# A change to a kernel

A Trainium2 kernel in raw Bass. Each change is traced through the code before it is run; then its result is given, and at the end why.

## The inputs

From the reference program:

~~~python
D_MODEL = 1024
BATCH = 1
SEQ = 256
DEPTH = 2
GRID_W = 64
CTX_LEN = 256
HEAD_DIM = 64
N_SLOTS = D_MODEL // HEAD_DIM
CONV_CH = D_MODEL // 2
CONV_W = 3
NA_HEADS = N_SLOTS // 2
NA_ROWS = 8
NA_COLS = 16
SWA_HEADS = N_SLOTS // 2
SWA_KV_HEADS = max(1, SWA_HEADS // 4)
SWA_WINDOW = 128
BLOCK = 128
DIFF_HEADS = N_SLOTS // 4
D_FF = 256 * math.ceil(8 * D_MODEL / 3 / 256)
N_EXPERTS = 8
TOP_K = 2
D_FF_EXPERT = D_FF // 2
ROPE_THETA = 10000.0
EPS = 1e-6
NEG = -1e30
N_EVEN = (DEPTH + 1) // 2
N_ODD = DEPTH // 2
NA_W = NA_HEADS * HEAD_DIM
EV_Q = 3 * CONV_CH + NA_W
EV_KV = 2 * NA_W
EV_OUT = CONV_CH + NA_W
C_Q = SWA_HEADS * HEAD_DIM
C_KV = SWA_KV_HEADS * HEAD_DIM
D_QK = DIFF_HEADS * 2 * HEAD_DIM
D_V = DIFF_HEADS * 2 * HEAD_DIM
OD_Q = C_Q + D_QK
OD_KV = 2 * C_KV + D_QK + D_V
OD_OUT = C_Q + D_V
DEPTH_2 = 1
A_HEAD_DIM = 64
A_HEADS_PER_GROUP = 4
A_GROUPS = ((128, 1), (512, 4), (2048, 16))
A_HEADS = A_HEADS_PER_GROUP * len(A_GROUPS)
B_HEADS = 8
B_NOPE = 64
def setup_inputs(seed=0):
    out = dict(first_inputs(seed))
    for name, value in second_inputs(seed + 1).items():
        if name != "x":
            out[name + "_2"] = value
    return out
def setup_inputs(seed=0):
    import zlib
    import numpy as np
    out = dict(_drawn_inputs(seed))
    spreads = {}
    factors = {'ev_q_g': 8.0,
     'ev_k_g': 8.0,
     'ev_rpb': 8.0,
     'od_cq_g': 8.0,
     'od_ck_g': 8.0,
     'od_sink': 8.0,
     'od_dq_g': 8.0,
     'od_dk_g': 5.448,
     'od_lam_q1': 3.032,
     'od_lam_k2': 5.406,
     'b_gate_2': 8.0,
     'mla_q_norm_2': 3.251,
     'od_subln_g': 3.112}
    for name, (base, spread) in spreads.items():
        noise = np.random.default_rng([zlib.crc32(name.encode()), seed]).standard_normal(out[name].shape)
        drawn = base * np.exp(spread * noise) if base else spread * noise
        out[name] = jnp.asarray(drawn.astype(out[name].dtype))
    for name, factor in factors.items():
        out[name] = (out[name] * factor).astype(out[name].dtype)
    return out
~~~

## The kernel

This version passes the check below. Parts that the changes do not touch are left out, as marked.

~~~python
import itertools
import math
from collections import Counter
from contextlib import ExitStack
import numpy as np
import concourse.bass as bass
from concourse import mybir
F32 = mybir.dt.float32
R32 = mybir.dt.float32r
U32 = mybir.dt.uint32
I32 = mybir.dt.int32
ALU = mybir.AluOpType
ACT = mybir.ActivationFunctionType
AX = mybir.AxisListType
D = 1024
# ... lines 16 to 18 left out
KT = D // 128
# ... lines 20 to 46 left out
VROW = {name: sum(n for _, n in VECTORS[:i]) for i, (name, _) in enumerate(VECTORS)}
ODD_ROWS = ("od_cq_g", "od_ck_g", "od_dq_g", "od_dk_g", "od_lam_q1", "od_lam_k1", "od_lam_q2", "od_lam_k2", "od_sink",
            "od_subln_g")
NODD = sum(SHAPES[name][1] for name in ODD_ROWS)
# ... lines 51 to 97 left out
    def then_inc(self, sem, n):
        return self
# ... lines 100 to 109 left out
JOINT = {
    "norm_v": ("nms", "xn_v", "ntm_v", "ntm_k", "nlo", "gain", "mms", "mxl", "mx_v"),
    "norm_a": ("nsq", "xn_a", "ntm_a", "nhi", "msq", "mxn", "mxh", "mx_a", "r0", "upon"),
    "root": ("nrs", "hrs", "lrs", "mrs", "prs"),
    "head_v": ("hrd", "hms", "hn", "qg", "qlo", "ocos", "orot", "olo", "dv_v", "v_v"),
    "head_a": ("hsq", "qhi", "ohi", "cv2", "dv_a", "v_a"),
    "conv_v": ("cu", "cw", "cv", "clo"), "conv_a": ("cg", "chi"),
    "att_v": ("neg", "pmix", "ptc_v", "fw", "fy", "flo"), "att_a": ("exp", "ptc_a", "fwe", "ocp", "fhi"),
# ... lines 118 to 124 stand in the diff
    "post_v": ("pms", "post", "pyo", "r2"),
    "turn": ("gt", "nt", "ht", "mt", "mqt"), "route": ("router", "rank", "shift"), "slot_in": ("gp", "gx", "scat"),
    "mods": ("mod", "spread"),
}
# ... lines 129 to 131 left out
        self.at, self.now, self.sems, self.counting, self.by = {}, Counter(), {}, True, {}
        self.repeat = False
    def did(self, name, *key, by=1):
        sem = SEM_OF.get(name, name)
        self.now[sem] += by
        if self.counting and not self.repeat:
            assert (name, *key) not in self.at, (name, key)
            assert self.by.setdefault(sem, self.engine) == self.engine, (name, sem)
            self.at[name, *key] = sem, self.now[sem]
        assert self.at[name, *key] == (sem, self.now[sem]), (name, key)
        return self.sems.get(sem), by
# ... lines 143 to 145 left out
class Due:
    def __init__(self, book, past=()):
        self.book, self.past = book, dict(past)
    def __call__(self, *events):
# ... lines 150 to 152 left out
        for event in events:
            sem, at = self.book.at[event]
            if self.past.get(sem, 0) < at:
                self.past[sem] = out[sem] = at
        return [(self.book.sems[sem], at) for sem, at in out.items()]
    def inner(self):
        return Due(self.book, self.past)
class Weight:
    def __init__(self, name, shape, at=None, turned=False):
        self.name, self.at, self.turned = name, [(0, n) for n in shape] if at is None else at, turned
    def __getitem__(self, idx):
# ... lines 164 to 176 left out
        return Weight(self.name, None, out, self.turned)
    def columns(self, *spans):
        return Weight(self.name, None, [*self.at[:-1], spans], self.turned)
# ... lines 180 to 183 left out
    def of(self, arrays):
# ... lines 185 to 187 left out
        at = [p for p in self.at if not (isinstance(p, tuple) and isinstance(p[0], tuple))]
        x = x[tuple(slice(*p) if isinstance(p, tuple) else p for p in at)]
        x = x.T if self.turned else x
        k, n = x.shape[0] // 128, x.shape[1]
        return x.reshape(k, 128, n).transpose(1, 0, 2).reshape(-1)
class Packed:
    def __init__(self):
        self.start, self.size, self.blocks = {}, Counter(), {}
    def place(self, w):
        key = w.key()
        if key not in self.start:
            n = 1
            for p in w.at:
                if isinstance(p, tuple):
                    n *= sum(b - a for a, b in (p if isinstance(p[0], tuple) else (p,)))
# ... lines 203 to 219 left out
def _build(nc, ctx, I, cst_d, scr_d, out_d, packed):
    W = {name: Weight(name, SHAPES[name]) for name in WEIGHTS}
    book = Book()
    did = book.did
# ... lines 224 to 242 left out
    H = E0(4 * D)
    h_t = [H[:, t * D:(t + 1) * D] for t in range(4)]
# ... lines 245 to 247 left out
    GBC, SM = E0(2048), E0(384)
# ... lines 249 to 287 left out
    YNT = [tuple(v3(cols(f"turned{t}_{i}_", B0 + 1024 * (t + 1) + 512 * i, 512, R32), 4) for i in range(2)) for t in range(3)]
# ... lines 289 to 321 left out
    Po = A3.some(4, 512) + [h_t[t][:, o:o + 512] for t in (2, 3) for o in (0, 512)]
    PTo, YNo = A3.some(2, 512), A3.some(2, 512)
    M = Region("moe", WORK)
# ... lines 325 to 330 left out
    MACC = M.some(2, 1024)
    M0 = M.col
    XSm = h_t[2:4]
# ... lines 334 to 337 left out
    XG = v3((cols("pair_hi", NCORE + 2 * D, 2048, R32), M(2048, R32)), KT)
# ... lines 339 to 347 left out
    PG, BG = S(1024), GBC
    GA = S.some(2, 2048)
    QA, KA, VA = v3(S(1536), 6), v3(S(1536), 6), v3(S(1536), 2)
    QZ = [H[:, 2 * D:2 * D + 1536], QA.rearrange("p c t -> p (c t)")]
# ... lines 352 to 411 left out
    MODS = [(0, 0, sh1, 0), (0, 1, sc1, 0), (0, 2, GBC, 2), (0, 3, sh2, 0), (0, 4, sc2, 0), (0, 5, GBC, 2),
            (1, 0, sh1b, 0), (1, 1, sc1b, 0), (1, 3, sh2b, 0), (1, 4, sc2b, 0),
            (1, 2, GBC[:, 0:D], 1), (1, 5, GBC[:, D:2 * D], 1)]
    def spr(p):
        if p < 2:
            return [("spr", p, hf) for hf in range(2)]
        return [("sprb" if MODS[p][3] else "spr", p)]
# ... lines 419 to 462 left out
    ODD_UNITS = [("cq", 0), ("cq", 1), *[("ckv", t) for t in range(4)], *PAIRS[0:6]]
# ... lines 464 to 472 left out
    def piece_free(r, p, kb):
        i = (r * 4 + p) * 4 + kb - 2
        return [("xgl", i // 16, i // 4 % 4, i % 4)] if i >= 0 else []
# ... lines 476 to 495 left out
    def next_tiles(at, *events):
# ... lines 497 to 499 left out
        while at["tile"] < len(TILES):
            i, t = at["tile"], TILES[at["tile"]]
            past = n if at.get("idle") and all(in_use[event] == n for event in events) else min(n - 1, busy)
            if t.gate != at["gate"] or t.slot not in at["slots"] or i >= n + at["ahead"] or (not t.sums and t.prev is not None and t.prev >= past):
# ... lines 504 to 510 left out
    def again(e, at, taken, body, finish=lambda: None):
        outer, before = at["due"], Counter(book.now)
# ... lines 513 to 517 left out
        after = Counter(book.now)
        book.now, book.repeat = Counter(before), True
        with e.Else():
            at.update(due=outer.inner(), gate="")
# ... lines 522 to 529 left out
    def summed_up():
        return [("acc", 1, 7, t, half) for t in range(2) for half in range(2)]
    def normed(N, p, k):
        return [(f, N, p, k if k < 2 else k - k % 2) for f in ("nhi", "nlo")]
    def h_done(stage, t):
# ... lines 535 to 537 left out
            return [("post", stage, t, half) for half in range(2)]
        if stage == "moe":
            return [("acc", 0, 7, t, half) for half in range(2)]
        return [("res", stage, half, t) for half in range(2)]
    class Unit:
        def __init__(self, qk, v, group, cols, first, last, n, pre, sink=None, diff=False, skew=False):
            self.qk, self.v, self.group, self.cols, self.first, self.last = qk, v, group, cols, first, last
            self.n, self.pre, self.sink, self.diff, self.skew = n, pre, sink, diff, skew
            self.total = sum(k[1] for k in qk[0][1])
    class Heads:
        def __init__(self, units, lag, p, pt, fin):
            self.units, self.lag, self.p, self.pt, self.fin = units, lag, p, pt, fin
            self.slot_of, self.held, self.sums, self.gates, self.ring, self.filled = {}, {}, {}, {}, "5", [16] * 40
            self.begun, self.turns, self.late = 16, {}, None
            c = 0
            for i, u in enumerate(units):
                for x in range(len(u.qk)):
# ... lines 555 to 557 left out
            self.order = [(i, x) for i, u in enumerate(units) for x in range(len(u.qk))]
# ... lines 559 to 562 left out
        def P(self, i, x):
            return self.p[self.slot_of[i, x]][:, 0:self.units[i].total]
        def PT(self, i):
            return self.pt[i % len(self.pt)][:, 0:self.units[i].total]
    HEADS = {}
# ... lines 568 to 572 left out
    def turned(st, i):
        return ("ptc_a" if by_scalar(st, i) else "ptc_v", st, i)
# ... lines 575 to 580 left out
    def l0_units():
        out = []
        for t in range(4):
            for h in range(8):
# ... lines 585 to 592 left out
                pre = [(f, "q", t, o) for f in ("qhi", "qlo")]
                for j in ((0, 1, 2, 3) if t < 2 else (2, 3)):
                    pre += [("qhi", "k", j, o), ("qlo", "k", j, o)]
                pre += [("brev",), ("rcol",)] if t < 2 else []
                pre += [("v_a" if j % 2 else "v_v", "l0", j) for j in range(4)]
                out.append(Unit([(q, keys)], v, t, slice(h * 64, (h + 1) * 64), h == 0, h == 7, t * 8 + h, pre,
# ... lines 599 to 602 left out
    def l1_units():
        out = []
        kv = [(f, "ck", t) for t in range(4) for f in ("ohi", "olo")] + [("cv2", t) for t in range(4)]
        for t in range(2):
            for h in range(8):
# ... lines 608 to 611 left out
                pre = kv + [(f, "cq", t, o) for f in ("ohi", "olo")]
                out.append(Unit([(q, keys)], v, t, slice(h * 64, (h + 1) * 64), h == 0, h == 7, [t * 8 + h], pre,
                                sink=SNK[:, h:h + 1]))
        for t in range(2):
            for h in range(4):
                qk = []
                for i in range(2):
                    r = slice(i * 64, i * 64 + 64)
                    qk.append((sub(DQ3, r, h, slice(t * 128, (t + 1) * 128)),
                               [(sub(DK3, r, h, slice(0, 512)), 512, None)]))
                v = [DV[:, j, h * 128:(h + 1) * 128] for j in range(4)]
                n = 16 + t * 8 + h * 2
                pre = [(f, *key) for f in ("ohi", "olo") for key in PAIRS[0:6] if key[1] == h // 2]
                pre += [("dv_a" if p else "dv_v", h // 2, p) for p in range(2)]
                out.append(Unit(qk, v, 2 + t, slice(h * 128, (h + 1) * 128), h == 0, h == 3, [n, n + 1], pre,
                                diff=True))
        return out
    HEADS["a1"] = Heads(l1_units(), 3, Po, PTo,
                        {**{t: (YNo[t], 4, CQY[t], 0) for t in range(2)},
                         **{2 + t: (YNo[t], 4, DQ3, t * 128) for t in range(2)}})
    def dil_units():
        out = []
        pre = [("sqk_a" if t else "sqk_v", n, t) for n in range(4) for t in range(2)]
        pre += [("sv_a" if t else "sv_v", n, t) for n in (4, 5) for t in range(2)]
        for t in range(2):
            for h in range(12):
# ... lines 638 to 642 left out
                out.append(Unit([(q, keys)], v, (t, g // 2), slice(at, at + 64), h in (0, 8), h == 11, [t * 12 + h], pre))
        return out
    HEADS["a2"] = Heads(dil_units(), 3, Ps, PTs, {(t, 1): (YA[t], 2, OAT, t * 128) for t in range(2)})
    def mla_units():
        out = []
        pre = [("mq_a" if hb else "mq_v", w, t, hb) for w in ("q", "k") for t in range(2) for hb in range(2)]
        pre += [("mv", t, hb) for t in range(2) for hb in range(2)]
        for t in range(2):
            for h in range(8):
# ... lines 652 to 654 left out
                out.append(Unit([(q, keys)], v, t, slice(h * 64, (h + 1) * 64), h == 0, h == 7, [t * 8 + h], pre))
        return out
    HEADS["a3"] = Heads(mla_units(), 3, Ps, PTs, {t: (YBs[t], 4, OBT, t * 128) for t in range(2)})
    over = {
        "a0": dict(fresh=[("qhi", "k", 3, 1), ("qlo", "k", 3, 1)], masks=[], out_free=[]),
        "a1": dict(fresh=[("xn_v", "o", 2), ("xn_a", "o", 3), ("res", ("ff2", 1), 1, 3)], masks=[("l1",)], out_free=[]),
# ... lines 661 to 663 left out
    for st, w in over.items():
        HEADS[st].fresh, HEADS[st].masks, HEADS[st].out_free = w["fresh"], w["masks"], w["out_free"]
# ... lines 666 to 670 left out
    HEADS["a0"].ring = HEADS["a1"].ring = HEADS["a2"].ring = "4"
    HEADS["a1"].gates = {14: 10, 18: 11}
# ... lines 673 to 680 left out
    CONV_AT = {f: FILLED.index(min(x for x in FILLED if x >= 8 * n + 8)) if n > 2 else -2 for n, f in enumerate(FEATS)}
    HEADS["a0"].filled, HEADS["a0"].begun = FILLED, 24
    HEADS["a2"].filled = [min(64, 18 + 2 * i) for i in range(40)]
    GATE_AT = {(n, t): HEADS["a2"].filled.index(16 * n + 12 + 4 * t) if n else -2 for n in range(4) for t in range(2)}
# ... lines 685 to 691 stand in the diff
    Q_AT = {2: 8, 3: 16}
    HEADS["a0"].turns = {i: [(("q", t), XQL[t], ("hn", "q", t), "st"[t % 2 == 0])] for t, i in Q_AT.items()}
    def pair_out(x, hf, p):
        return x[:, 2 * hf:2 * hf + 2, p * 256:p * 256 + 256].rearrange("p c (t n) -> p t c n", t=2)
    def tensor_program(e):
        due = Due(book)
        state = dict(tile=0, due=due, gate="", sums=iter(()), loads=None, adds=None)
# ... lines 699 to 717 left out
        def sums(p, jj):
            l, part = MODS[p][:2]
            o = part * D + jj * 256
# ... lines 721 to 879 left out
        def paired():
# ... lines 881 to 898 left out
            for half in range(2):
# ... lines 900 to 902 left out
                for t in range(2):
                    for k in range(4):
                        for s, n in state["due"](*fin_done("a1", t)):
# ... lines 906 to 915 left out
        def mod_product(p, hf, kh, ring="m"):
            l, part = MODS[p][:2]
            at = part * D + hf * 512
# ... lines 919 to 939 left out
        def norm_turn(N, p, ring="6"):
            w = NORM[N]
            if "raw" in w:
                for k0 in range(0, KT, 2):
                    take(ring, "nt", N, p, k0)
                for t in range(2):
                    for k in range(KT):
# ... lines 947 to 950 left out
                        m = tr(bank("nt", N, p, k - k % 2)[:, o:o + 128], h_t[t][:, k * 128:(k + 1) * 128])
# ... lines 952 to 971 left out
        def attend(st, fill=()):
            A = HEADS[st]
            for i in A.steps():
                for p, jj in A.sums.get(i, ()):
                    sums(p, jj)
                if A.has(i):
                    u = A.units[i]
                    for s, n in state["due"](*u.pre):
                        e.wait_ge(s, n)
                    for x, (q, keys) in enumerate(u.qk):
                        b = take(A.ring, "score", st, i, x)
                        at = u.total
# ... lines 984 to 1002 left out
                advance(fill, A.filled[i] - (A.filled[i - 1] if i else A.begun))
# ... lines 1004 to 1006 left out
                if A.has(j):
# ... lines 1008 to 1011 left out
                    for c in range(A.units[j].total // 128):
                        m = tr(b[:, c * 128:(c + 1) * 128], p[:, c * 128:(c + 1) * 128])
                    m.then_inc(*done("turn", st, j))
                j = i - A.lag - 1
                if A.has(j):
                    u = A.units[j]
                    if u.first:
                        take("o", "o", st, u.group)
                    for s, n in state["due"](turned(st, j)):
                        e.wait_ge(s, n)
                    pt, last = A.PT(j), u.total // 128 - 1
                    for c in range(last + 1):
                        m = e.matmul(bank("o", st, u.group)[:, u.cols], pt[:, c * 128:(c + 1) * 128], u.v[c],
                                     start=c == 0, stop=c == last)
                    m.then_inc(*done("pv", st, j))
                j = i - A.lag - 3
                if A.has(j) and A.units[j].last and A.units[j].group != A.late:
# ... lines 1029 to 1058 left out
        state.update(sums=iter(SUMS[0:2]), loads=(0, 1), adds=(2,))
# ... lines 1060 to 1072 left out
        state.update(loads=None, adds=None)
# ... lines 1074 to 1096 left out
        for blk in range(2):
            bs = slice(blk * 1408, (blk + 1) * 1408)
            if blk == 0:
                feat_halves([(("ff1", 0, 0), W["ffn_w1"][0][:, bs], 0), (("ff3", 0, 0), W["ffn_w3"][0][:, bs], 0)], AT4f, 2,
                            lambda half, k: normed("f", half, k), "7", lambda: norm_turn("f", 1, "y"))
                if book.counting:
                    open_slots.extend((slot_f, slot_g))
                    lent.update({s: [("prod", "o", 0, 1, 3), ("res", ("o", 0), 1, 3)] for s in (slot_f, slot_g)})
                    state.update(loads=(0, 1, slot_f), adds=(2, slot_g))
# ... lines 1106 to 1109 left out
            if blk and book.counting:
                state.update(loads=(0, 1, 2, slot_f, slot_g))
# ... lines 1112 to 1121 left out
        state.update(loads=None, adds=None)
# ... lines 1123 to 1131 left out
        advance(fill, HEADS["a1"].begun - 16)
        for t in range(4):
            head_turn(("ck", t), XR[(2 + t) % 4][:, 128:384], 2, [("orot", "ck", t)], "x")
        attend("a1", fill)
        for half in range(2):
            tile, hi, lo = use(W["od_w_out"][0][512:1024, half * 512:half * 512 + 512], 4, 512)
            for t in range(2):
                for k in range(4):
                    for s, n in due(*fin_done("a1", 2 + t)):
# ... lines 1141 to 1148 left out
        def state_turned(t, half):
            for s, n in due(h_done(("o", 1), t)[half]):
                e.wait_ge(s, n)
            for k in range(half * 4, half * 4 + 4):
                o = k % 2 * 256 + t * 128
                m = tr(bank("mt", k - k % 2)[:, o:o + 128], h_t[t][:, k * 128:(k + 1) * 128])
# ... lines 1155 to 1184 left out
        def gather(r, p):
            b = take("8", "gp", r, p)
            for o in range(2):
                for t in range(2):
                    for s, n in state["due"](("hot", r, 2 * p + o, t)):
# ... lines 1190 to 1206 left out
        def hidden(r, ex, c):
            f0, fw = CH[c]
            bs = {nm: take("8", "h" + nm, r, ex, c) for nm in ("1", "3")}
            for k0 in (0, 4):
                for nm in ("1", "3"):
                    if book.counting and (r, ex, c, k0, nm) == (0, 0, 0, 4, "3"):
                        open_slots.extend(slot_m)
                        lent.update({s: [("prod", "o", 1, 1, 1), ("res", ("o", 1), 1, 1)] for s in slot_m})
                    tile, hi, lo = use(W["moe_w" + nm][0, ex, k0 * 128:(k0 + 4) * 128, f0:f0 + fw], 4, fw,
                                       "again" if r else "")
                    for k in range(k0, k0 + 4):
                        for s, n in state["due"](("xgh", r, ex // 2, k // 2), ("xgl", r, ex // 2, k // 2)):
# ... lines 1219 to 1222 left out
                    m.then_inc(*done("hid", r, ex, c, k0, nm))
                    consumed(tile, "hid", r, ex, c, k0, nm)
        def turn_hidden(r, ex, c):
            n = CH[c][1] // 128
            b = take("8", "hturn", r, ex, c)
            for s, n_ in state["due"](("hmul", r, ex, c)):
# ... lines 1229 to 1232 left out
        def scatter(r, ex):
            pt = PTm[ex // 2 % 2][:, ex % 2 * 256:ex % 2 * 256 + 256]
            for t in range(2):
                for half in range(2):
                    hs = slice(half * 512, half * 512 + 512)
                    b = take("8", "scat", r, ex, t, half)
                    for s, n in state["due"](("pt", r, ex // 2), ("yph", r, ex, half), ("ypl", r, ex, half)):
                        e.wait_ge(s, n)
                    e.matmul(b, pt[:, t * 128:(t + 1) * 128], YP[1][:, hs], start=True, stop=False)
                    m = e.matmul(b, pt[:, t * 128:(t + 1) * 128], YP[0][:, hs], start=False, stop=True)
                    m.then_inc(*done("scat", r, ex, t, half))
        def experts(r):
            gather(r, 0)
            for ex in range(8):
# ... lines 1247 to 1254 left out
                for k0 in range(0, 11, 2):
                    m_ = min(2, 11 - k0)
                    tile, hi, lo = use(W["moe_w2"][0, ex, k0 * 128:(k0 + m_) * 128, :], m_, D, "again" if r else "")
                    for k in range(k0, k0 + m_):
                        for s, n in state["due"](("hth", r, ex, k // 4), ("htl", r, ex, k // 4)):
# ... lines 1260 to 1277 left out
        def last_scattered():
            if not book.repeat:
                return scatter(0, 7)
            past = dict(turn_of), dict(holder)
            for d, x in ((turn_of, rings), (holder, held)):
                d.clear()
                d.update(x)
            scatter(0, 7)
            for d, x in zip((turn_of, holder), past):
                d.clear()
                d.update(x)
# ... lines 1289 to 1339 left out
        for nm, x, k_, st in (("a", OAT, 2, "a2"), ("b", OBT, 4, "a3")):
# ... lines 1341 to 1346 left out
        for half in range(2):
# ... lines 1348 to 1372 left out
        for t, half in yb:
# ... lines 1374 to 1382 left out
    def scalar_program(e):
        at = dict(tile=0, due=Due(book), gate="", ahead=2, slots={0, 1, 2, *slot_e})
        def due(*events):
            return at["due"](*events)
        def feed(*events):
            for i, t in next_tiles(at, *events):
                if t.sums:
                    continue
                for s, n in due((f"raw{t.slot}", i)):
                    e.wait_ge(s, n)
                e.activation(t.hi(), t.raw(), ACT.Copy).then_inc(*did("hi", i))
        def norm_square(N, t):
# ... lines 1395 to 1397 left out
            e.activation(w["xs"][t], h_t[t], ACT.Square, accum_out=SS[:, t:t + 1]).then_inc(*did("nsq", N, t))
        def norm_scale(N, t):
            for s, n in due(("nrs", N, t)):
                e.wait_ge(s, n)
            e.activation(NORM[N]["xs"][t], h_t[t], ACT.Copy, scale=SS[:, t:t + 1]).then_inc(*did("xn_a", N, t))
# ... lines 1403 to 1451 left out
        def attend(st, fill=None):
# ... lines 1453 to 1455 left out
            for i in A.steps():
# ... lines 1457 to 1488 left out
                if A.has(j) and A.units[j].last:
# ... lines 1490 to 1501 left out
                    if st == "a1" and not u.diff:
# ... lines 1503 to 1520 left out
        e.dma_start(VT[:, 0:sum(n for _, n in VECTORS)], I["vectors"]).then_inc(*did("vt", by=16))
        for t in range(4):
            e.dma_start(h_t[t], xs_d[t]).then_inc(*did("d_xc" if t > 1 else "d_x", t % 2, by=16))
# ... lines 1524 to 1541 left out
        for v, x in enumerate((I["c"], I["c_ctx"].rearrange("(o n) -> o n", o=1))):
            e.dma_start(CB[:, v * D:(v + 1) * D], x.broadcast_to([128, D])).then_inc(
# ... lines 1544 to 1633 left out
        at["slots"].update((slot_f, slot_g))
# ... lines 1635 to 1669 left out
        def paired(i):
            for key in PAIRS:
# ... lines 1672 to 1674 left out
                if i == PAIR_AT[key] + 1 and kind == "dv" and p:
# ... lines 1676 to 1678 left out
                    e.activation(DV[:, 2:4, hf * 256:hf * 256 + 256], v3(bank("od", *key), 2), ACT.Copy).then_inc(*did("dv_a", hf, p))
                    empties(("od", *key), ("dv_a", hf, p))
# ... lines 1681 to 1708 left out
        attend("a1", paired)
# ... lines 1710 to 1712 left out
        def state_square(t, *past):
            for s, n in due(*h_done(("o", 1), t), *past):
                e.wait_ge(s, n)
            e.activation(XSm[t], h_t[t], ACT.Square, accum_out=SS[:, t:t + 1]).then_inc(*did("msq", t))
# ... lines 1717 to 1724 left out
        def state_scaled(t):
            for s, n in due(("mrs", t)):
                e.wait_ge(s, n)
            e.activation(XSm[t], h_t[t], ACT.Copy, scale=SS[:, t:t + 1]).then_inc(*did("mxn", t))
            high("mxh", (t,), XSP[t][0], XSm[t], ("mxn", t))
        for s, n in due(("rw",), ("score", "a1", len(HEADS["a1"].units) - 1, 1)):
# ... lines 1731 to 1745 left out
        at["slots"].update(slot_m)
        at.update(ahead=3, idle=True)
        feed(("rank",))
        at.update(ahead=2, idle=False)
        def gathered(r, p):
# ... lines 1751 to 1753 left out
            e.activation(PTm[p % 2], bank("gp", r, p), ACT.Copy).then_inc(*did("pt", r, p))
            empties(("gp", r, p), ("pt", r, p))
            for kb in (1, 0, 2, 3):
                feed(("gx", r, p, kb))
                if kb % 2:
# ... lines 1759 to 1764 left out
                    m.then_inc(*did("gxt_a", r, p, kb))
                    empties(("gx", r, p, kb), ("gxt_a", r, p, kb))
# ... lines 1767 to 1770 left out
        def piece_hi(r, p, kb):
            high("xgh", (r, p, kb), XG[0][:, kb * 2:kb * 2 + 2, :], v3(TMG[kb % 2], 2),
                 (("gxt_a" if kb % 2 else "gxt_v"), r, p, kb), *xg_free(r, 2 * p, "hid", 2, 4, "3"))
        def silu(r, ex, c):
            fw = CH[c][1]
            feed(("hid", r, ex, c, 4, "3"))
            for s, n in due(("hid", r, ex, c, 4, "1"), *hd_free(r, ex, c, "hmul")):
                e.wait_ge(s, n)
            e.activation(SILm[(3 * ex + c) % 2][:, 0:fw], bank("h1", r, ex, c)[:, 0:fw],
                         ACT.Silu).then_inc(*did("hsil", r, ex, c))
            empties(("h1", r, ex, c), ("hsil", r, ex, c))
        def turned_hi(r, ex, c):
            fw = CH[c][1]
            feed(("hturn", r, ex, c))
            high("hth", (r, ex, c), HT[0][:, c * 4:c * 4 + fw // 128, :], v3(bank("hturn", r, ex, c)[:, 0:fw], fw // 128),
                 ("hturn", r, ex, c), *xg_free(r, ex, "y", 10))
        def experts(r):
            gathered(r, 0)
            for ex in range(8):
# ... lines 1790 to 1795 left out
                turned_hi(r, ex, 0)
                silu(r, ex, 2)
                turned_hi(r, ex, 1)
                feed(("y", r, ex, 2))
                turned_hi(r, ex, 2)
# ... lines 1801 to 1806 stand in the diff
            for half in range(2):
                high("yph", (r, ex, half), YP[0][:, half * 512:half * 512 + 512], bank("y", r, ex, half),
                     *([("yg", r, ex, half)] if r or ex > 5 else [("y", r, ex, 10)]), *xg_free(r, ex, "scat", 1, 1))
        experts(0)
        def once_more(r):
# ... lines 1812 to 1822 left out
        e.dma_start(BG, I["b_gate_2"].rearrange("(o n) -> o n", o=1).broadcast_to([128, 2 * D])).then_inc(
            *did("bg", "row", by=16))
        e.dma_start(PG, I["norm_mix_post_2"].rearrange("(o n) -> o n", o=1).broadcast_to([128, D])).then_inc(
# ... lines 1826 to 1916 left out
        def post_square(name, half, t, b, junk, c, prod, *past):
            feed(prod)
            for s, n in due(prod, *past, *([("r2", t)] if name == "mlp" else [])):
# ... lines 1920 to 1934 left out
        e.dma_start(PG2, I["norm_mlp_post_2"].rearrange("(o n) -> o n", o=1).broadcast_to([128, D])).then_inc(
# ... lines 1936 to 1947 left out
        past = []
        for t in range(2):
            for half in range(2):
                post_square("mlp", half, t, bank("mlp2", t, half), JK, 16, ("prod", "mlp2", t, half), *past)
                past = [("psq", "mlp", half, t)]
    def vector_program(e):
        at = dict(tile=0, due=Due(book), gate="", chain=0, ahead=2, sums=0, slots={0, 1, 2, *slot_e}, begun=None, owed=[])
        def due(*events):
            return at["due"](*events)
# ... lines 1957 to 1961 left out
        def feed(*events):
            n = max([place[event] for event in events], default=0)
            for i, t in next_tiles(at, *events):
                if t.sums:
                    at["owed"].append(i)
                    continue
                while at["owed"] and held_by(at["owed"][0]) <= loaded().index(i):
                    add(9)
                for s, m in due(("hi", i)):
                    e.wait_ge(s, m)
                e.tensor_tensor(t.lo(), t.raw(), t.hi().bitcast(F32), ALU.subtract).then_inc(*did("lo", i))
            while at["sums"] and at["owed"] and at["owed"][0] < n:
                add(at["sums"])
# ... lines 1975 to 1988 left out
        def summed(i, t):
# ... lines 1990 to 1994 left out
            for c in range(2):
                for s, n in due(raw_of(i, c)):
                    e.wait_ge(s, n)
                for v in range(nv):
# ... lines 1999 to 2001 left out
                    m = e.scalar_tensor_tensor(out=junk, in0=slot_raw[t.slot][:, c * 1024:c * 1024 + 1024], scalar=1.0,
                                               in1=CB[:, v * D:(v + 1) * D], op0=ALU.mult, op1=ALU.mult, accum_out=x)
# ... lines 2004 to 2021 left out
            e.tensor_tensor(x, x, b3, ALU.add).then_inc(*did("gsum" if gate else "spr", p))
# ... lines 2023 to 2043 left out
        def norm_mean(N, t):
            means("nms", (N, t), SS[:, t:t + 1], D, ("nsq", N, t))
        def norm_even(N, t):
            if t % 2 == 0:
                for s, n in due(("nrs", N, t), ("nsq", N, t)):
                    e.wait_ge(s, n)
                e.tensor_scalar(NORM[N]["xs"][t], h_t[t], SS[:, t:t + 1], None, ALU.mult).then_inc(*did("xn_v", N, t))
# ... lines 2051 to 2089 left out
        def gain(name, sc, v, *ps):
            added(max(ps))
            s3 = sc.rearrange("p (k v) -> p k v", v=2)[:, :, v]
            for s, n in due(("vt",), *[x for p in ps for x in spr(p)]):
# ... lines 2094 to 2102 left out
        def spread(p, hf):
            for s, n in due(("spread", p, hf)):
                e.wait_ge(s, n)
            e.tensor_copy(MODS[p][2][:, hf * 8:hf * 8 + 8], bank("spread", p, hf)[:, 0:8]).then_inc(*did("spr", p, hf))
# ... lines 2107 to 2208 left out
        def attend(st, fill=None, between=None):
# ... lines 2210 to 2212 left out
            for i in A.steps():
# ... lines 2214 to 2218 left out
                if A.has(i):
                    u = A.units[i]
                    for x, (_, keys) in enumerate(u.qk):
# ... lines 2222 to 2234 left out
                        if u.sink is not None:
                            e.tensor_reduce(neg, b[:, 0:u.total], AX.X, ALU.max).then_inc(*link())
# ... lines 2237 to 2279 left out
                if A.has(j) and not by_scalar(st, j):
# ... lines 2281 to 2283 left out
                    e.tensor_copy(A.PT(j), bank("turn", st, j)[:, 0:A.units[j].total]).then_inc(*did("ptc_v", st, j))
# ... lines 2285 to 2427 left out
        at.update(sums=4, ahead=2)
        out_lo("a0", 3)
        for half in range(2):
# ... lines 2431 to 2471 left out
        for blk in range(2):
# ... lines 2473 to 2488 left out
            for half in range(2):
# ... lines 2490 to 2493 left out
                for t in range(4):
# ... lines 2495 to 2498 left out
                    gated(("ff2", blk), half, t, bank("ff2", blk, half, t),
                          GBC[:, (t // 2) * D + half * 512:(t // 2) * D + half * 512 + 512], TMPf[t],
                          ("prod", "ff2", blk, half, t), *spr(5), *before)
# ... lines 2502 to 2516 left out
        def odd_scale(*key):
            w_, nh, c, (xn, _, _) = odd_unit(*key)
            past = [("orot", *turned_kind(*ODD_UNITS[c - 2]))] if c > 1 else [*normed_lo("o", 1)]
            head_scale(key, bank("od", *key)[:, 0:w_], nh, 64, SSN[c % 8], xn, ("prod", "od", *key), *past)
# ... lines 2521 to 2525 left out
        def odd_cosine(*key):
# ... lines 2527 to 2530 left out
            past = [("ht", *turned_kind(*ODD_UNITS[c - 4]))] if c > 3 else []
            for s, n in due(("hn", *key), ("tab",), *past):
# ... lines 2533 to 2567 left out
        def paired(i):
            for key in PAIRS:
# ... lines 2570 to 2573 left out
                if i == PAIR_AT[key] + 1 and kind == "dv" and not p:
# ... lines 2575 to 2577 left out
                    e.tensor_copy(DV[:, 0:2, hf * 256:hf * 256 + 256], v3(bank("od", *key), 2)).then_inc(*did("dv_v", hf, p))
                    empties(("od", *key), ("dv_v", hf, p))
# ... lines 2580 to 2629 left out
        attend("a1", paired, paired_scale)
        for half in range(2):
# ... lines 2632 to 2635 left out
            for t in range(2):
                if not half:
                    feed(("prod", "o", 1, half, t))
                gated(("o", 1), half, t, bank("o", 1, half, t), GBC[:, half * 512:half * 512 + 512],
                      HEADS["a1"].p[half * 2 + t], ("prod", "o", 1, half, t), *spr(10))
                empties(("o", 1, half, t), ("rt", ("o", 1), half, t))
        for t, k0 in ((0, 0), (1, 4)):
# ... lines 2643 to 2649 left out
            means("mms", (t,), SS[:, t:t + 1], D, ("msq", t))
# ... lines 2651 to 2713 left out
        at["slots"].update(slot_m)
        def onehots(r, exs, first=False):
# ... lines 2716 to 2719 left out
            for ex in exs:
                for t in range(2):
# ... lines 2722 to 2725 left out
                    e.tensor_scalar(PM[t][:, ex, :], iota, src[:, c:c + 1], SELM[:, c:c + 1], ALU.is_equal,
                                    ALU.mult).then_inc(*did("hot", r, ex, t))
        def split_more(n, *events):
            at["ahead"], at["idle"], usual = n, True, at["ahead"]
            feed(*events)
            at.update(ahead=usual, idle=False)
        def gathered(r, p):
# ... lines 2733 to 2735 left out
            for kb in (0, 2):
# ... lines 2737 to 2743 left out
                m.then_inc(*did("gxt_v", r, p, kb))
                empties(("gx", r, p, kb), ("gxt_v", r, p, kb))
                if (r, p, kb) == (0, 0, 0):
                    split_more(3, ("gx", r, p, kb))
                for piece in (0,) if kb == 0 else (1, 2, 3):
                    pair = slice(piece * 2, piece * 2 + 2)
                    low("xgl", (r, p, piece), XG[1][:, pair, :], v3(TMG[piece % 2], 2), XG[0][:, pair, :],
                        ("xgh", r, p, piece))
        def hidden(r, ex, c):
            i, fw = (3 * ex + c) % 2, CH[c][1]
            feed(("hid", r, ex, c, 4, "3"))
            for s, n in due(("hsil", r, ex, c), ("hid", r, ex, c, 4, "3"), *hd_free(r, ex, c, "hturn")):
                e.wait_ge(s, n)
            e.tensor_tensor(HDm[i][:, 0:fw], SILm[i][:, 0:fw], bank("h3", r, ex, c)[:, 0:fw],
                            ALU.mult).then_inc(*did("hmul", r, ex, c))
            empties(("h3", r, ex, c), ("hmul", r, ex, c))
        def turned_lo(r, ex, c):
# ... lines 2761 to 2763 left out
            low("htl", (r, ex, c), HT[1][:, k, :], v3(bank("hturn", r, ex, c)[:, 0:fw], fw // 128), HT[0][:, k, :],
                ("hth", r, ex, c))
            empties(("hturn", r, ex, c), ("htl", r, ex, c))
        def scattered(r, ex):
            for t in range(2):
                for half in range(2):
                    feed(("scat", r, ex, t, half))
# ... lines 2771 to 2777 stand in the diff
                        e.wait_ge(s, n)
                    if (r, ex) == (0, 0):
                        m = e.tensor_scalar(dst, b, g, None, ALU.mult)
                    else:
                        m = e.scalar_tensor_tensor(out=dst, in0=b, scalar=g, in1=dst, op0=ALU.mult, op1=ALU.add)
                    m.then_inc(*did("acc", r, ex, t, half))
                    empties(("scat", r, ex, t, half), ("acc", r, ex, t, half))
        def experts(r):
# ... lines 2786 to 2789 left out
            for ex in range(8):
                hidden(r, ex, 0)
                if ex == 0:
                    onehots(r, (2, 3))
                if ex:
                    scattered(r, ex - 1)
                hidden(r, ex, 1)
# ... lines 2797 to 2805 stand in the diff
                feed(("y", r, ex, 2))
                turned_lo(r, ex, 2)
                if ex % 2 and ex < 7:
                    gathered(r, (ex + 1) // 2)
                feed(("y", r, ex, 10))
                if r or ex < 7:
# ... lines 2812 to 2817 stand in the diff
                    e.wait_ge(s, n)
                yb = bank("y", r, ex, half)
                e.tensor_tensor(yb, yb, GBC[:, D + half * 512:D + half * 512 + 512], ALU.mult).then_inc(*did("yg", r, ex, half))
            for half in range(2):
                hs = slice(half * 512, half * 512 + 512)
                low("ypl", (r, ex, half), YP[1][:, hs], bank("y", r, ex, half), YP[0][:, hs], ("yph", r, ex, half))
                empties(("y", r, ex, half), ("ypl", r, ex, half))
# ... lines 2825 to 2895 left out
        for g in range(2):
# ... lines 2897 to 2901 left out
            for t in range(2):
# ... lines 2903 to 2909 left out
                past = ("latl", 0, 0) if c == 11 else ("ht", "s", (c - 3) // 2, (c - 3) % 2)
                for s, n in due(("lrs", g, t), past):
# ... lines 2912 to 2996 left out
        def post_scaled(name, half, t, bk, yo, gn, *events):
            hs = slice(half * 512, half * 512 + 512)
# ... lines 2999 to 3001 left out
            if name == "mlp":
                m = e.scalar_tensor_tensor(out=yo[:, hs], in0=bank(*bk), scalar=SS[:, 24 + t:25 + t], in1=gn[:, hs],
                                           op0=ALU.mult, op1=ALU.mult)
            else:
                m = e.tensor_tensor(yo[:, hs], bank(*bk), gn[:, hs], ALU.mult)
            m.then_inc(*did("pyo", name, half, t))
            empties(bk, ("pyo", name, half, t))
        def post(name, t, c, bk, yo, gn):
# ... lines 3010 to 3013 left out
            means("pms", (name, t), m, D, ("v", at["chain"]))
            post_scaled(name, 1, t, bk, yo, gn)
            for half in range(2):
                hs = slice(half * 512, half * 512 + 512)
                for s, n in due(("prs", name, t), ("pyo", name, half, t)):
                    e.wait_ge(s, n)
                e.scalar_tensor_tensor(out=h_t[t][:, hs], in0=yo[:, hs], scalar=m, in1=h_t[t][:, hs], op0=ALU.mult,
# ... lines 3021 to 3052 left out
    def packed_rows(t, at=0, n=None):
        w_ = t.k * t.n
        return bass.AP(tensor=I[t.src.name].tensor, offset=packed.place(t.src) + at, ap=[[w_, 128], [1, n or w_]])
    def gpsimd_program(e):
        at = dict(due=Due(book))
        due = at["due"]
# ... lines 3059 to 3067 left out
        def bias(p, hf):
# ... lines 3069 to 3072 left out
            o = part * D + hf * 512
            e.dma_start(GROW[i][4:5, :], I["ada_b"][l:l + 1, o:o + 512]).then_inc(*did(f"bias{i}", p, hf, by=16))
        def gate_rows(p, *sums):
            n_ = MODS[p][3]
            rows = scr_d["gates"][p, 0:n_ * D]
# ... lines 3078 to 3083 left out
            e.dma_start(MODS[p][2], rows.rearrange("(o n) -> o n", o=1).broadcast_to([128, n_ * D])).then_inc(
# ... lines 3085 to 3093 left out
        def residual(stage, half, t, tmp):
            dst = h_t[t][:, half * 512:half * 512 + 512]
# ... lines 3096 to 3124 left out
        for half in range(2):
# ... lines 3126 to 3168 left out
        for s, n in due(("turn", "a1", len(HEADS["a1"].units) - 1), *spr(8)):
            e.wait_ge(s, n)
        e.tensor_copy(v3(XSm[1], KT), sh2b.rearrange("p (k v) -> p k v", v=2)[:, :, 0:1].broadcast_to([128, KT, 128])).then_inc(
            *did("shb"))
        for half in range(2):
            for t in range(2):
# ... lines 3175 to 3190 stand in the diff
            e.wait_ge(s, n)
        e.memset(QZ[0], 0.0)
        e.memset(QZ[1], 0.0).then_inc(*did("qz"))
        for g in range(2):
# ... lines 3195 to 3207 left out
    def sync_program(e):
        at = dict(tile=0, due=Due(book), gate="")
# ... lines 3210 to 3231 left out
        for t in range(2):
            for half in range(2):
                hs = slice(half * 512, half * 512 + 512)
                for s, n in at["due"](("post", "mlp", t, half)):
                    e.wait_ge(s, n)
                e.dma_start(out_d[0, t * 128:(t + 1) * 128, hs], h_t[t][:, hs]).then_inc(*did("out", t, half, by=16))
# ... lines 3238 to 3266 left out
def kernel(**inputs):
# ... lines 3268 to 3283 left out
    scr_d = {"bias": nc.dram_tensor("bias_scratch", (120, 128), F32, kind="Internal").ap(),
             "gates": nc.dram_tensor("gate_scratch", (12, 2 * D), F32, kind="Internal").ap()}
    out_d = nc.dram_tensor("out_0", (1, 256, D), F32, kind="ExternalOutput").ap()
# ... lines 3287 to 3291 left out
~~~

## The check

Each version is built for the chip and then run in the instruction-level simulator with its race detector on. The run must end, and the outputs must be finite and agree with the reference within bounds. A version can fail by a data race, a semaphore race, a deadlock, NaN or inf, wrong values, a read of memory that it has not written, or a refusal by the build. The simulator fills memory that was never written with NaN and refuses most reads of bytes that still belong to an earlier tile. The race detector takes semaphore waits and drains, with what follows from them, as order. Queue order serves between TensorE's matmuls and transposes, except in the row-tile case below; on another engine it does not order a compute instruction's write after an earlier compute instruction's read, whatever the distance. It also counts as data races, when nothing orders them, two engines on one PSUM bank and 32-partition quadrant, reads included; two matmuls from different row tiles of one tiling mode into one bank and quadrant; and two Pool instructions in which different Q7 cores both read or both write the same 16 partitions, the cores being counted from each operand's start partition. A wait on an engine's compute instruction covers its earlier compute instructions. Most reads of SBUF or PSUM bytes last written under another tensor's name are refused, padding included.

## Change 1, to the kernel above

~~~diff
--- before.py
+++ after.py
@@ -118,7 +118,7 @@
     "mod_v": ("grow", "spr", "stq_lo", "msum", "gsum", "gcp"), "mod_a": ("silu", "stq_hi", "cb"),
     "ff_v": ("fth", "fhl", "rt", "tsq", "thl"), "ff_a": ("fsil", "fhh", "trl", "thh"),
     "lam_v": ("tab", "lam_s", "lam_u"), "route_v": ("mdf", "sel", "mcnt", "gts"),
-    "moe_v": ("hot", "gxt_v", "xgl", "hmul", "htl", "yg", "acc", "ypl"), "moe_a": ("pt", "gxt_a", "xgh", "hsil", "hth", "yph"),
+    "moe_v": ("hot", "gxt_v", "xgl", "hmul", "htl", "yg", "acc", "hgate", "hpre", "ypl"), "moe_a": ("pt", "gxt_a", "xgh", "hsil", "hth", "yph"),
     "mix_v": ("srot", "sqk_v", "sv_v", "kps", "lms", "latn", "latc", "latl", "kper", "gcopy"),
     "mix_a": ("sx", "sqk_a", "sv_a", "lsq", "lath", "gsig"),
     "mla_v": ("mk", "mv", "mrot", "mq_v", "mwo", "mixed", "mixl"), "mla_a": ("mqc", "mq_a", "mixh"),
@@ -685,7 +685,8 @@
     def settled(i, lag):
         return not any(i - lag < CONV_AT[f] <= i for f in FEATS[1::2])
     HEADS["a1"].begun = 32
-    HEADS["a1"].filled = [min(160, 40 + 8 * i) + min(max(2 * (i - 23), 0), 8) + min(max(4 * (i - 27), 0), 8) for i in range(40)]
+    SPREAD = [36, 40, 44, 48, 53, 58, 64, 69, 74, 80, 85, 90, 96]
+    HEADS["a1"].filled = [(SPREAD[i] if i < 13 else min(160, 96 + 8 * (i - 12))) + min(max(2 * (i - 23), 0), 8) + min(max(4 * (i - 27), 0), 8) for i in range(40)]
     PAIR_AT = {key: HEADS["a1"].filled.index(16 * n + 16) if n > 1 else n - 2 for n, key in enumerate(PAIRS)}
     for n, key in enumerate(PAIRS[0:6]):
         HEADS["a1"].turns[PAIR_AT[key] + 3] = [(key, XR[(n + 2) % 4], ("orot", *key), "4")]
@@ -1801,6 +1802,10 @@
                 if ex % 2 and ex < 7:
                     gathered(r, (ex + 1) // 2)
                 feed(("y", r, ex, 10))
+                if (r, ex) == (0, 6):
+                    at.update(ahead=3, idle=True)
+                    feed(("y", r, ex, 10))
+                    at.update(ahead=2, idle=False)
                 if r or ex < 7:
                     output_hi(r, ex)
         def output_hi(r, ex):
@@ -2771,7 +2776,7 @@
                     b, dst = bank("scat", r, ex, t, half), MACC[t][:, half * 512:half * 512 + 512]
                     g = GATE[:, t * 8 + ex:t * 8 + ex + 1]
                     past = [("acc", r, ex - 1, t, half)] if ex else [("acc", 0, 7, t, half)] if r else []
-                    past = past + ([("hpre", t, half)] if (r, ex) == (0, 6) else [])
+                    past = past + ([("hpre", t, half)] if (r, ex) == (0, 6 + t) else [])
                     if r or ex > 5:
                         dst = h_t[t][:, half * 512:half * 512 + 512]
                     for s, n in due(("scat", r, ex, t, half), ("sel",), ("gts",), *past):
@@ -2797,9 +2802,13 @@
                 if not r and ex == 1:
                     at["taken"] = ask(e, at)
                 turned_lo(r, ex, 0)
+                if (r, ex) in ((0, 6), (0, 7)):
+                    sum_gated(ex - 6, 0)
                 if ex == 0:
                     onehots(r, (4, 5, 6, 7))
                 hidden(r, ex, 2)
+                if (r, ex) in ((0, 6), (0, 7)):
+                    sum_gated(ex - 6, 1)
                 if (r, ex) == (0, 0):
                     choice_gates()
                 turned_lo(r, ex, 1)
@@ -2812,6 +2821,14 @@
                     output_lo(r, ex)
             if r:
                 scattered(r, 7)
+        def sum_gated(t, half):
+            hs, gs = (slice(o + half * 512, o + half * 512 + 512) for o in (0, D))
+            for s, n in due(("acc", 0, 5, t, half), *spr(11)):
+                e.wait_ge(s, n)
+            e.tensor_tensor(MACC[t][:, hs], MACC[t][:, hs], GBC[:, gs], ALU.mult).then_inc(*did("hgate", t, half))
+            for s, n in due(("hgate", t, half), *([("acc", 0, 6, t, half)] if t else [])):
+                e.wait_ge(s, n)
+            e.tensor_tensor(h_t[t][:, hs], h_t[t][:, hs], MACC[t][:, hs], ALU.add).then_inc(*did("hpre", t, half))
         def output_lo(r, ex):
             for half in range(2) if r or ex > 5 else ():
                 for s, n in due(("y", r, ex, 10), *spr(11)):
@@ -3175,16 +3192,6 @@
                 residual(("o", 1), half, t, HEADS["a1"].p[half * 2 + t])
         for t in range(2):
             rsqrt("mrs", (t,), SS[:, t:t + 1], ("mms", t))
-        for t in range(2):
-            for half in range(2):
-                hs, gs = (slice(o + half * 512, o + half * 512 + 512) for o in (0, D))
-                pace = [("acc", 0, 5, 1, 1), ("hid", 0, 6, 2, 4, "3"), ("y", 0, 6, 2), ("y", 0, 6, 6)][2 * t + half]
-                for s, n in due(("acc", 0, 5, t, half), pace, *spr(11)):
-                    e.wait_ge(s, n)
-                e.tensor_tensor(MACC[t][:, hs], MACC[t][:, hs], GBC[:, gs], ALU.mult).then_inc(*did("hgate", t, half))
-                for s, n in due(("hgate", t, half)):
-                    e.wait_ge(s, n)
-                e.tensor_tensor(h_t[t][:, hs], h_t[t][:, hs], MACC[t][:, hs], ALU.add).then_inc(*did("hpre", t, half))
         for t in range(2):
             norm_rsqrt("s", t)
         for s, n in due(("scat", 1, 7, 1, 1), *summed_up()):
~~~

### Trace

1. The hunks, in order.
- JOINT: `hgate` and `hpre` join the semaphore group `moe_v`, which VectorE counts.
- `HEADS["a1"].filled`: a new fill schedule through `SPREAD`; `PAIR_AT` and `HEADS["a1"].turns` derive from it.
- Scalar `experts`: at (r, ex) = (0, 6) a second `feed(("y", r, ex, 10))` with `ahead=3, idle=True`; touches weight slots and `hi` events.
- Vector `scattered`: the wait on `("hpre", t, half)` moves from (0, 6) to (0, 6 + t); touches `h_t[t]`.
- Vector `experts`: calls `sum_gated(ex - 6, 0)` and `sum_gated(ex - 6, 1)` at ex = 6, 7 of round 0.
- New vector `sum_gated`: multiplies `MACC[t]` by `GBC[:, D:]`, adds it into `h_t[t]`.
- GpSimd: the same two operations and their waits are removed.

2. `PAIR_AT`. Old list: 40 + 8i, so 48, 64, 80, 96 stand at i = 1, 3, 5, 7. New list: 48 at 3, 64 at 6, 80 at 9, 96 at 12; then 96 + 8(i − 12) gives 112 at 14, 128 at 16, 144 at 18, 160 at 20. The tail terms are unchanged: 168 at 27, 176 at 29. The final value 176 equals 16·10 + 16, so every n from 2 to 10 finds its index. First step: 36 − `begun` 32 = 4; all increments are non-negative.

3. Are the pair results ready before the units that need them? `turns` for `PAIRS[0:6]` fall at `PAIR_AT + 3`: n = 0..5 give 1, 2, 6, 9, 12, 15 (before: 1, 2, 4, 6, 8, 10). The first diff unit is index 16 and its `pre` holds `ohi`/`olo` of `PAIRS[0:6]` with `key[1] == h // 2`; those turns are all issued by step 15. It also needs `("dv_v", 0, p=0)` and `("dv_a", 0, p=1)`, made at `PAIR_AT[key] + 1`. For n = 6 and 7 that is step 15 and step 17 (before: 10 and 12). If n = 6 and 7 are both `dv` keys with hf = 0, the n = 7 product is issued by `advance(fill, ...)` in step 16, after unit 16 has already waited on its `pre`, which would be a cycle. If the hf = 0 `dv` keys lie inside `PAIRS[0:6]` (`ODD_UNITS` takes those six), they finish by step 13. The definition of `PAIRS` is left out, so this cannot be settled; it stays open as a deadlock risk.

4. Semaphore `moe_v`. `did` asserts one engine per semaphore: `self.by.setdefault(sem, self.engine) == self.engine`. `hgate` and `hpre` are now incremented only in `vector_program`, so it holds. Each key occurs once, under r = 0. The body of `again`, with its repeated counting, is mostly left out; `sum_gated` sits in the first `experts(0)` only.

5. VectorE order, round 0. `scattered(r, ex - 1)` runs inside iteration ex, before `hidden(r, ex, 1)`.
- ex = 6: `scattered(0, 5)` gives `acc(0,5,t,half)` in `MACC`; then `sum_gated(0, 0)`, `sum_gated(0, 1)`.
- ex = 7: `scattered(0, 6)` writes `h_t` since `ex > 5`; then `sum_gated(1, 0)`, `sum_gated(1, 1)`.
- `scattered(0, 7)` comes later, outside this loop.

6. `h_t[0]`. `hgate(0, half)` waits `("acc", 0, 5, 0, half)`, the last writer of `MACC[0]`. `hpre` waits `hgate`. `scattered(0, 6)` at t = 0 has (0, 6) == (0, 6 + 0) and waits `hpre(0, half)` before its read-modify-write. That chain is whole.

7. `h_t[1]`. `scattered(0, 6)` at t = 1 no longer waits `hpre`; it adds expert 6 first, waiting `("acc", 0, 5, 1, half)`. `sum_gated(1, half)` then waits `hgate(1, half)` and `("acc", 0, 6, 1, half)` before its add. `scattered(0, 7)` at t = 1 waits `hpre(1, half)` and `acc(0,6,1,half)`. All three events precede their waits in program order, so no self-wait arises. The sum is h + e6 + gated(MACC) + e7; only the order of fp32 adds changes. Expert 6 is already gated through `yg` for `ex > 5`. For t = 0, `scattered(0, 7)` waits `acc(0,6,0,half)`, which followed `hpre`.

8. Write after read on `h_t`. Earlier readers are `msq` and `mxn` on ScalarE and `state_turned` on TensorE; the earlier writer is `residual(("o", 1), ...)` on GpSimd. VectorE's first write of `h_t[0]` follows `acc(0,5,0,half)`, which waited `("scat", 0, 5, ...)` and `("sel",)`. That `scat` covers TensorE's earlier transposes and waited `yph` from ScalarE, which covers ScalarE's earlier `msq` and `mxn`; those waited `h_done(("o", 1), t)`. For `h_t[1]`, `scattered(0, 6)` waits `scat(0, 6, ...)` and inherits the same order. `GBC[:, D:2D]` is read after `spr(11)`, as written in the first wait. `MACC` and `GBC` are both written before these reads under their own names.

9. Legality. Both new operations are `tensor_tensor` on VectorE with two fp32 SBUF inputs of 128 × 512 starting at partition 0, so both inputs start in one quadrant. No space is added.

10. Waits lost on GpSimd. The block waited `acc(0,5,...)`, `hid(0,6,2,4,"3")`, `y(0,6,2)`, `y(0,6,6)` and `spr(11)`. Next comes `norm_rsqrt("s", t)`; by analogy with `rsqrt("mrs", ..., ("mms", t))` it needs the mean `nms`, but its body is left out. Then `due(("scat", 1, 7, 1, 1), *summed_up())` precedes the memsets of `QZ`; `acc(1,7,...)` is later on VectorE than every `hgate` and `hpre`, so reuse of `MACC` or `H` there is ordered. Any other engine that waits on a later `acc` also covers `hgate` and `hpre`, since a wait covers that engine's earlier instructions. `h_done("moe")` uses `acc(0,7,t,half)`, later than all four `hpre`.

11. The extra scalar feed. `ahead=3` lets ScalarE split one tile further ahead, one whose slot's previous user is already consumed at `("y", 0, 6, 10)`. ScalarE then waits `raw{slot}` before `output_hi(0, 6)`. Does that load depend on `yph(0, 6)`? The slot's previous user is consumed no later than TensorE's `y(0,6,10)`; TensorE reaches `y(0,6,10)` needing `hth`/`htl(0,6,·)` and `scatter(0,5)` inputs among others, and not `yph(0,6)`, which `scatter(0,6)` waits for in the next iteration. The `hi` write carries only the raw wait, and the raw load follows the slot's release. The sync program's load conditions are left out, including the `loads`/`adds` handling of `sums` tiles.

12. Weighing. No printed line gives a certain fault. The riskiest new access is the add into `h_t[1]` in `sum_gated(1, half)`, closed by the wait on `("acc", 0, 6, t, half)` before it and by `("hpre", t, half)` at (0, 7) after it. The possible faults, in order of being met: a cycle from late `dv` products in step 3, then a race on shared scratch from the shifted pair schedule. Both rest on unprinted lines. The version is expected to pass, with deadlock the likeliest alternative.

Verdict before the run: it passes the check (chance of passing: 66 in 100).

### Result

The version deadlocked.

~~~text
DeadlockException: Deadlock detected!
simulate(): machine quiescent with 11 timeline(s) still parked — deadlock:
  Core 0: ACT waits for DVE, DVE waits for PE, PE waits for ACT.
  The program has branches, so an instruction said to be still to come may never run.
  Core 0: ACT is stuck at I-14120 (Activation, kernel.py:1469): s_att_v (Sem160) is 66 and must be >= 67. DVE I-17143 (TensorReduce, kernel.py:2246) would add 1, but DVE is stuck at it; 105 more instructions would add to it.
  Core 0: DVE is stuck at I-17143 (TensorReduce, kernel.py:2246): s_score (Sem104) is 48 and must be >= 49. PE I-4395 (Matmult, kernel.py:757) would add 1, but comes 3 instructions after I-4392, where PE is stuck; 55 more instructions would add to it.
  Core 0: PE is stuck at I-4392 (EventSemaphore, just before kernel.py:755): s_head_a (Sem140) is 56 and must be >= 57. ACT I-14127 (Activation, kernel.py:1680) would add 1, but comes 4 instructions after I-14120, where ACT is stuck; 3 more instructions would add to it.
  Core 0: PL is stuck at I-19703 (DMACopy, kernel.py:3097): s_mod_v (Sem156) is 62 and must be >= 63. DVE I-17186 (TensorCopy, kernel.py:2036) would add 1, but comes 23 in
~~~

## Trying a fix

Step 3's open cycle: the 49th score (32 + 16 before it) is unit 16's; PE's wait for `s_head_a` 57 is `dv_a`, from ACT I-14127. Likely unit 18 meets the same with n = 9. Only `pv` reads `DV`; waiting there keeps `SPREAD`.

~~~diff
--- before.py
+++ after.py
@@ -978,5 +978,5 @@
                 if A.has(i):
                     u = A.units[i]
-                    for s, n in state["due"](*u.pre):
+                    for s, n in state["due"](*[x for x in u.pre if x[0] not in ("dv_v", "dv_a")]):
                         e.wait_ge(s, n)
                     for x, (q, keys) in enumerate(u.qk):
@@ -1019,5 +1019,5 @@
                     if u.first:
                         take("o", "o", st, u.group)
-                    for s, n in state["due"](turned(st, j)):
+                    for s, n in state["due"](turned(st, j), *[x for x in u.pre if x[0] in ("dv_v", "dv_a")]):
                         e.wait_ge(s, n)
                     pt, last = A.PT(j), u.total // 128 - 1
~~~

With `lag` 3, `pv` of units 16 and 18 falls in steps 20 and 22. If the `dv` keys are n = 6 to 9 in `hf` order, their copies fall in steps 15, 17, 19 and 21, each before its reader. `DV` stays guarded. The remaining risks are an order that other left-out code drew from the earlier score wait, and a later fault from the shifted schedule or the gated sums. A pass is likelier than not. Chance of passing: 72 in 100.

The patched version passed the check.

The run confirms that waiting for the `DV` copies at `pv` cures the cycle while `SPREAD` and the gated sums stay; the patched version was not run on a chip. No order is added: the same events are waited on later. The `n = 9` case of unit 18 and the order of the `dv` keys are guesses at left-out lines. That `pv` alone reads `DV` holds for the printed lines. The hunks were not tested alone.

## Why change 1 failed

A wait placed before an instruction also holds back everything behind it in that engine's queue, so each awaited event must be reachable without that queue's later work. The Trainium skill, "PSUM — Partial Sum Buffer", states that ScalarE and VectorE queues are strict FIFO and that TensorE's matmuls start in program order. Before the change 128 stood at index 11, so for n = 7 the copy fell in step 12, ahead of the wait in step 16.

A chip would hang too (not run): the Trainium skill, "Debugging Trainium Hangs", lists unsatisfiable semaphore waits as a cause.

The trace in hindsight. Step 3 reached the fault and left it open, but it is false in "this cannot be settled". The printed code excludes its escape, "If the hf = 0 `dv` keys lie inside `PAIRS[0:6]`": `turns` gives every key of that slice an `("orot", *key)` and a turn, and `pre` takes their `ohi`/`olo`, while `dv` keys are plain copies into `DV`. So `dv` keys have n ≥ 6. Unit 16 needs two of them, the later has n ≥ 7, and its copy comes at step 17 or after. Its product is completed by `advance(fill, ...)` in step 16 or later, after TensorE's wait on unit 16's `pre`. This holds for any order of the `dv` keys in `PAIRS`.

Step 12 is thus false in "No printed line gives a certain fault" and in "Both rest on unprinted lines" as far as the cycle goes. The indices of steps 2 and 3 recount correctly. The second fault named, a race on shared scratch, was not reported for the patched version, which keeps the same schedule.

To carry over. When a change shifts a schedule from which producer steps are derived, recompute for each consumer the step of its wait against the step where each awaited event is issued on every engine. Where a list's definition is unseen, bound its order from how its slices are used before leaving a cycle open.
